# A change to a kernel

A Trainium2 kernel in raw Bass. Each change is traced through the code before it is run; then its result is given, and at the end why.

## The inputs

From the reference program:

~~~python
D_MODEL = 1024
BATCH = 1
SEQ = 512
DEPTH = 2
GRID_W = 64
CTX_LEN = 256
D_MIX = D_MODEL
D_FOURIER = D_MIX // 2
FOURIER_GROUPS = 8
FOURIER_GW = D_FOURIER // FOURIER_GROUPS
D_MLSTM = D_MIX - D_FOURIER
MLSTM_HEADS = 4
MLSTM_HD = D_MLSTM // MLSTM_HEADS
N_GATE = 4 * MLSTM_HEADS
D_IN = D_FOURIER + 2 * D_MLSTM + N_GATE
CONV_K = 3
CHUNK = 128
D_FF = 2816
N_MOD = 9
FFN_RES = 0.5
EPS = 1e-6
kernel_name = "hybrid_fourier_mlstm_macaron_dit"
_drawn_inputs = setup_inputs
def setup_inputs(seed: int = 0) -> dict:
    key = jax.random.key(seed)
    ks = jax.random.split(key, 20)
    nrm = lambda k, shape, s: jax.random.normal(k, shape, jnp.float32) * s
    forget_bias = jnp.linspace(3.0, 6.0, MLSTM_HEADS, dtype=jnp.float32)
    gb = nrm(ks[14], (DEPTH, 4, MLSTM_HEADS), 0.1)
    gb = gb + jnp.stack([jnp.zeros_like(forget_bias), forget_bias,
                         jnp.zeros_like(forget_bias), forget_bias])[None]
    return {
        "x": nrm(ks[0], (BATCH, SEQ, D_MODEL), 1.0),
        "c": nrm(ks[1], (BATCH, D_MODEL), 1.0),
        "ctx": nrm(ks[2], (BATCH, CTX_LEN, D_MODEL), 1.0),
        "c_ctx": nrm(ks[3], (D_MODEL,), 1.0),
        "w_ada": nrm(ks[4], (DEPTH, D_MODEL, N_MOD * D_MODEL), 0.5 * D_MODEL ** -0.5),
        "b_ada": nrm(ks[5], (DEPTH, N_MOD * D_MODEL), 0.02),
        "norm_w": 1.0 + nrm(ks[6], (DEPTH, 6, D_MODEL), 0.05),
        "w_ff_in": nrm(ks[7], (DEPTH, 2, D_MODEL, 2 * D_FF), D_MODEL ** -0.5),
        "w_ff_out": nrm(ks[8], (DEPTH, 2, D_FF, D_MODEL), D_FF ** -0.5),
        "w_in": nrm(ks[9], (DEPTH, D_MODEL, D_IN), D_MODEL ** -0.5),
        "w_fmix": nrm(ks[10], (DEPTH, FOURIER_GROUPS, FOURIER_GW, FOURIER_GW), FOURIER_GW ** -0.5),
        "conv_w": nrm(ks[11], (DEPTH, CONV_K, CONV_K, D_MLSTM), (CONV_K * CONV_K) ** -0.5),
        "conv_b": nrm(ks[12], (DEPTH, D_MLSTM), 0.02),
        "w_qkv": nrm(ks[13], (DEPTH, 3, MLSTM_HEADS, MLSTM_HD, MLSTM_HD), MLSTM_HD ** -0.5),
        "gate_b": gb,
        "mlstm_norm_w": 1.0 + nrm(ks[15], (DEPTH, D_MLSTM), 0.05),
        "w_out": nrm(ks[16], (DEPTH, D_MIX, D_MODEL), D_MIX ** -0.5),
    }
def setup_inputs(seed=0):
    import zlib
    import numpy as np
    out = dict(_drawn_inputs(seed))
    spreads = {}
    factors = {'conv_b': 3.072, 'mlstm_norm_w': 4.469}
    for name, (base, spread) in spreads.items():
        noise = np.random.default_rng([zlib.crc32(name.encode()), seed]).standard_normal(out[name].shape)
        drawn = base * np.exp(spread * noise) if base else spread * noise
        out[name] = __import__('jax').numpy.asarray(drawn.astype(out[name].dtype))
    for name, factor in factors.items():
        out[name] = (out[name] * factor).astype(out[name].dtype)
    return out
~~~

## The kernel

This version passes the check below. Parts that the changes do not touch are left out, as marked.

~~~python
from contextlib import ExitStack, contextmanager
import numpy as np
import concourse.bass as bass
from concourse import mybir
F32 = mybir.dt.float32
F32R = mybir.dt.float32r
BF16 = mybir.dt.bfloat16
ALU = mybir.AluOpType
ACT = mybir.ActivationFunctionType
AX_X = mybir.AxisListType.X
P = 128
D = 1024
KC = D // P
# ... lines 14 to 22 left out
SLOT = 2048
# ... lines 24 to 26 left out
START = 1
# ... lines 28 to 121 left out
def build(nc, x_in, w_ada0, w_ada_t, c_row_in, w_ff_in, w_ff_out, w_in, w_gates, w_out, w_qkv, cvec_in, gate_b_in,
          b_col_in, nw_col_in, nw_out_in, convw_in, convb_in, hn_w_in, fmix_in, dft_l_in, dft_c_in, dft_g_in, tri_in, x_out, gate_out_rows, nm_store, out):
    ctx = ExitStack()
    with ctx:
# ... lines 126 to 146 left out
        w_hi, w_lo = ([w_all[:, i, a, :] for i in range(2)] for a in range(2))
        acc = sb("acc", [P, 2, HB])
        junk = sb("junk", [P, D], BF16)
        silu_row = sb("silu_row", [P, 2, D])
# ... lines 151 to 302 left out
        S = {}
        for name in (
            "c_in silu_one row_spread x_late mod_made mod_act early_consts consts pool_consts ada0_used dve_consts "
            "c_late shift_mm shift_read shift_sb shift_cols scale_one xT_sb first_mod first_act first_hi first_lo "
            "w_raw0 w_raw1 w_hi w_lo w_used "
            "ada_raw ada_used c_row silu_row fin_read gate_cols row_mm gate_sb gate_st silu_c "
# ... lines 309 to 375 left out
        def mixer_act(act, sub, split_w, first_out, late_split, load_constants):
# ... lines 377 to 380 left out
            def evac(ch):
                n = n0 + ch // 2 + (1 if ch >= 4 else 0)
                act.wait_ge(S["w_used"], 2 * n + ch % 2 + 1 + START)
# ... lines 384 to 390 left out
            def conv_silu(h):
                act.wait_ge(S["conv"], 4 * m + h + 1)
                nc.scalar.activation(convT[:, h, :], convT[:, h, :], ACT.Silu).then_inc(S["conv_silu"], 1)
            def split(s):
                split_w(n0 + s, (n0 + s) % 2, KC * 16 if s == 2 else SLOT)
# ... lines 396 to 416 left out
            nc.scalar.activation(g_abs, g_abs, ACT.Exp, scale=-1.0).then_inc(S["g_exp"], 1)
# ... lines 418 to 444 left out
            def take(dst, src, scale, signal):
                nc.scalar.activation(dst, src, ACT.Copy, scale=scale).then_inc(S[signal], 1)
            def project(h, a):
                dst, b0 = ((qT, 2), (kT, 4), (ktok, 2), (vtok, 4))[a]
                act.wait_ge(S["qkv_mm"], 4 * (4 * m + h) + a + 1)
                for g in range(2):
# ... lines 451 to 457 left out
                    ins = nc.scalar.activation(to, src, ACT.Copy, scale=float(HD) ** -0.5 if a in (1, 2) else 1.0)
# ... lines 459 to 502 left out
        def mixer_dve(dve, own, sub, split_w, first_out):
# ... lines 504 to 509 left out
            def split(s):
                split_w(n0 + s, (n0 + s) % 2, KC * 16 if s == 2 else SLOT)
# ... lines 512 to 530 left out
            def gates_copy():
                dve.wait_ge(S["w_used"], 2 * (n0 + 3) + START)
# ... lines 533 to 685 left out
            dve.wait_ge(S["w_used"], 2 * (n0 + 7) + START)
# ... lines 687 to 718 left out
        def mixer_pe(pe, sub, turn_late, banks_free):
# ... lines 720 to 724 left out
            def chunk(ch, groups):
                n = n0 + ch // 2 + (1 if ch >= 4 else 0)
                pe.wait_ge(S["w_lo"], n + 1 + START)
# ... lines 728 to 730 left out
                lo = w_lo[n % 2][:].rearrange("p (k n) -> p k n", k=KC)
# ... lines 732 to 751 left out
            pe.wait_ge(S["w_lo"], n + 1 + START)
            hi = w_hi[n % 2][:, 0:KC * 16].rearrange("p (k j) -> p k j", k=KC)
            lo = w_lo[n % 2][:, 0:KC * 16].rearrange("p (k j) -> p k j", k=KC)
# ... lines 755 to 905 left out
                added(h, 0)
                dft(h)
                added(h, 1)
                maxima(h, 1)
                inter(h, 0)
                intra(h, 0)
                inter(h, 1)
                intra(h, 1)
            pe.wait_ge(S["comb"], 2 * HEADS * (m + 1))
        @block.sync
        def _(sp):
            loop = plain_loop(sp)
            def load(n, par, src, width=SLOT, split=None):
                if not isinstance(n, int) or n >= 2:
                    sp.wait_ge(S["w_lo"], n - 1 + START)
                dst = raw[par][:, 0:width] if split is None else raw[par][:].rearrange("p (c n) -> p c n", c=split)
                sp.dma_start(dst, src).then_inc(S[f"w_raw{par}"], 16)
            def unit(count, half, u):
                l, h = divmod(half, HALVES)
                sp.wait_ge(S["ada_used"], 2 * count + START)
                src = w_ada_t[l].rearrange("(h u) p k -> u p h k", u=4)[u, :, h, :]
                sp.dma_start(acc[:].rearrange("p a n -> p (a n)"), src).then_inc(S["ada_raw"], 16)
            def shift(k):
                sp.dma_start(shift_unit(k), w_ada0[k]).then_inc(S["shift_raw"][k], 16)
            def scale(k):
                sp.dma_start(scale_unit(k), w_ada_t[0, KC + k]).then_inc(S["scale_raw"][k], 16)
            def load_x(tiles, name):
                for t in tiles:
                    sp.dma_start(x[:, t, :], x_in[t]).then_inc(S[name], 16)
            def maxima_rows(sub):
                m = sub["mix"]
                sp.wait_ge(S["nm_hi"], m + 1)
                sp.wait_ge(S["nm_lo"], m + 1)
                sp.dma_start(nm_store.rearrange("a r n -> r a n"), hj_all[0:64, :, 0, 0:P].bitcast(F32)).then_inc(S["nm_st"], 16)
                sp.wait_ge(S["nm_st"], 16 * (m + 1))
                sp.wait_ge(S["w_used"], 2 * (sub["slot"] + 7) + START)
                for a in range(2):
                    rows = nm_store[a].rearrange("(d k h) n -> d h k n", d=2, h=HEADS)
                    for d, k0, k1, t0 in ((0, 2, 6, 0), (0, 0, 2, 4), (1, 0, 6, 0)):
                        src = rows[d, :, k0:k1, :] if d == 0 else rows[d, :, k1 - 1::-1, :]
                        p0 = 8 * a + 4 * d
                        dst = xn_lo[p0:p0 + 4, KC - 1, t0 * P:(t0 + k1 - k0) * P].bitcast(F32).rearrange("p (k n) -> p k n", n=P)
                        sp.dma_start(dst, src).then_inc(S["nm_in"], 16)
            sp.dma_start(cvec[:], cvec_in).then_inc(S["c_in"], 16)
            shift(0)
            sp.dma_start(x[:, 0, :], x_in[0]).then_inc(S["x_first"][0], 16)
            shift(1)
            for t in range(1, GT):
                sp.dma_start(x[:, t, :], x_in[t]).then_inc(S["x_first"][t], 16)
            for dst, src in ((b_col[:], b_col_in), (nw_col[:], nw_col_in)):
                sp.dma_start(dst, src).then_inc(S["early_consts"], 16)
            shift(2)
            shift(3)
# ... lines 959 to 971 stand in the diff
                sp.dma_start(dst, src).then_inc(S["consts"], 16)
            for sub in SUBS:
                l, j, n0 = sub["l"], sub["j"], sub["slot"]
                par0 = n0 % 2
                if sub["kind"] == "ffn":
                    for k in range(LEAD):
                        if n0 + k > 1:
                            load(n0 + k, (par0 + k) % 2, w_ff_in[l, j // 2, k])
                    w = w_ff_out[l, j // 2].rearrange("(s c p) n -> s p c n", c=2, p=P)
                    ahead = range(LEAD, FC + LEAD)
                    load(n0 + LEAD, (par0 + LEAD) % 2, w_ff_in[l, j // 2, 0])
                    for k in ahead:
                        if k + 1 in ahead:
                            load(n0 + k + 1, (par0 + k + 1) % 2, w_ff_in[l, j // 2, k + 1 - LEAD])
                        if k == LEAD and sub["fast"] and sub["st"]:
                            sp.wait_ge(S["xs"], sub["xn"])
                            for t in range(NT):
                                sp.dma_start(x_out[t], x[:, t, :]).then_inc(S["xs_out"], 16)
                        if k == FC + LEAD - 1:
                            load(n0 + sub["in_slots"], (par0 + sub["in_slots"]) % 2, w[0], split=2)
                        if sub["fast"] and k >= 2 * LEAD:
                            for what in sub["units_in"][k - 2 * LEAD]:
                                unit(*what)
                else:
                    src = w_in[l].rearrange("(k p) n -> p k n", p=P)
                    for s in range(7):
                        if s == 2:
                            load(n0 + 2, par0, w_gates[l], KC * 16)
                        else:
                            c0 = (D // 2, 3 * D // 4, 0, 0, D // 4, D, 5 * D // 4)[s]
                            load(n0 + s, (par0 + s) % 2, src[:, :, c0:c0 + 256], split=KC)
                    w = w_out[l].rearrange("(s c p) n -> s p c n", c=2, p=P)
                for g in range(len(sub["groups"])):
                    pb = (n0 + sub["in_slots"] + g * sub["k_slots"]) % 2
                    held = None
                    for s, n, par, what, st in out_steps(sub, g, loop, 0):
                        if sub["kind"] == "mix" or g or not isinstance(s, int) or s:
                            load(n, (pb + par) % 2, w[s], split=2)
                        if sub["fast"] and g == 0 and isinstance(s, int) and s == 1:
                            sp.wait_ge(S["prod"], 6 * ST * (sub["st"] + 1) - 1)
                            if sub["st"]:
                                sp.wait_ge(S["xs_out"], 16 * NT * sub["st"])
                            for t in range(NT):
                                sp.dma_start(x[:, t, :], (x_out if sub["st"] else x_in)[t]).then_inc(S["x_back"], 16)
                        if sub["kind"] == "mix" and g == 0 and s == 1:
                            maxima_rows(sub)
                        if held is not None:
                            unit(*held)
                        held = what
            for p_ in range(NTL):
                sp.wait_ge(S["x_new"], SUBS[-1]["y"] + p_ + 1)
                sp.dma_start(out[p_], x[:, p_, :]).then_inc(S["out_dma"], 16)
            sp.wait_ge(S["out_dma"], 16 * NTL)
        @block.gpsimd
        def _(pool):
# ... lines 1027 to 1082 left out
            def sums(sub, q, par, first=False, second=False):
# ... lines 1084 to 1087 left out
                if second:
                    pool.wait_ge(S["w_used"], 2 * (sub["slot"] + 2 * LEAD) + START)
# ... lines 1090 to 1098 left out
            pool.wait_ge(S["w_lo"], START)
            nc.gpsimd.tensor_tensor(w_lo[0][:, 0:SLOT], raw[0][:], w_hi[0][:, 0:SLOT].bitcast(F32), ALU.subtract).then_inc(S["w_lo"], 1)
# ... lines 1101 to 1116 left out
        def _(act):
            loop = plain_loop(act)
            def split_w(n, par, width=SLOT):
                if isinstance(n, int) and n >= N_SLOTS:
                    return
                act.wait_ge(S[f"w_raw{par}"], n * 8 + (16 - 8 * par))
                if not isinstance(n, int) or n >= 2:
                    act.wait_ge(S["w_used"], n * 2 - 2 + START)
                nc.scalar.activation(w_hi[par][:, 0:width], raw[par][:, 0:width], ACT.Copy).then_inc(S["w_hi"], 1)
            def hj(sub, g, c, hs, b):
# ... lines 1127 to 1133 left out
                act.wait_ge(S["w_used"], hs - 3 + START)
# ... lines 1135 to 1153 left out
            def prenorm_stat(xi, t, i):
                nc.scalar.activation(dummy, x[:, t, :], ACT.Square, scale=1.0 / 32,
# ... lines 1156 to 1158 left out
            def prenorm_scale(xi, t, i):
                act.wait_ge(S["rs2"], xi + 1)
                nc.scalar.activation(ys(i), x[:, t, :], ACT.Copy, scale=stat[:, i, 5:6]).then_inc(S["xs"], 1)
# ... lines 1162 to 1165 left out
            def mean_square(yi, i, src):
                nc.scalar.activation(dummy, src, ACT.Square, scale=1.0 / 32, accum_out=stat[:, i, 0:1]).then_inc(S["y_sq"], 1)
# ... lines 1168 to 1172 left out
            def square_y(sub, g, i):
# ... lines 1174 to 1176 left out
                else:
                    act.wait_ge(S["w_used"], 2 * n_end + START)
# ... lines 1179 to 1186 left out
            def to_mixer(prev, sub):
# ... lines 1188 to 1194 left out
                split_w(n0 + 1, (n0 + 1) % 2)
                late_scale(prev, sub, 1)
                late_split(prev, sub, 0)
                late_stat(prev, sub, 2)
                late_scale(prev, sub, 2)
            def load_constants(sub):
                l, j = sub["l"], sub["j"]
                if sub["kind"] == "mix":
                    act.wait_ge(S["xn_done"], sub["xn"])
                    act.dma_start(qkv_w, w_qkv[l].rearrange("a h d e -> d a h e")).then_inc(S["mix_const"], 16)
                    for dst, src in ((fmix_w, fmix_in[l]), (dft_g, dft_g_in), (tri, tri_in)):
                        act.dma_start(dst, src).then_inc(S["mix_const"], 16)
            def gate_store(sub, b):
                act.wait_ge(S["row_mm"], sub["gate"] + 1)
                if sub["fast"]:
                    act.wait_ge(S["h_done"], sub["proj"] + sub["in_slots"])
                if sub["y"]:
                    act.wait_ge(S["x_new"], sub["y"])
                rows = gate_row[0:2 * KC, 0, 0:P]
                nc.scalar.activation(rows, ps[0:2 * KC, b, 0:P], ACT.Copy).then_inc(S["gate_sb"], 1)
                act.wait_ge(S["gate_sb"], sub["gate"] + 1)
                act.dma_start(gate_out_rows, rows).then_inc(S["gate_st"], 16)
            def gate_load(sub):
                act.wait_ge(S["gate_st"], 16 * (sub["gate"] + 1))
                src = gate_out_rows.rearrange("(k s) p -> s k p", s=2)
                for s in range(2):
                    act.dma_start(gate_row[:, s, :].rearrange("q (k p) -> q k p", p=P), src[s:s + 1].to_broadcast([P, KC, P])).then_inc(S["gate_in"], 16)
            def first_out(sub):
                nb = sub["slot"] + sub["in_slots"]
                for c in range(2):
                    hj(sub, 0, c, 2 * nb + c, nb % 2 * 2 + c)
            act.dma_start(silu_row[0:1, 0], c_row_in[:, 0]).then_inc(S["c_row"], 16)
            act.wait_ge(S["c_in"], 16)
            nc.scalar.activation(silu_c[:], cvec[:], ACT.Silu).then_inc(S["silu_c"], 1)
            act.wait_ge(S["c_row"], 16)
            nc.scalar.activation(silu_row[0:1, 0], silu_row[0:1, 0], ACT.Silu).then_inc(S["silu_one"], 1)
            def turned_copy(t):
                act.wait_ge(S["xT"], t + 1)
                b = first_bank(t)
                nc.scalar.activation(xT_first[:, :, t * P:(t + 1) * P], ps[:, b:b + 2, :].rearrange("p b (c w) -> p (b c) w", w=P),
                                     ACT.Copy).then_inc(S["xT_sb"], 1)
            def first_stat(t):
                act.wait_ge(S["x_first"][t], 16)
                prenorm_stat(t, t, t)
            act.wait_ge(S["row_spread"], 1)
            nc.scalar.activation(silu_row[:, 0, :], psum_tile(1), ACT.Copy).then_inc(S["silu_row"], 1)
            act.wait_ge(S["pool_consts"], 2)
            first_stat(0)
            first_stat(1)
            prenorm_scale(0, 0, 0)
            first_stat(2)
            prenorm_scale(1, 1, 1)
            prenorm_scale(2, 2, 2)
            turned_copy(0)
# ... lines 1249 to 1256 stand in the diff
                part = xT_first[:, k, :]
# ... lines 1258 to 1265 stand in the diff
                    b, col, _, wd = part
                    ins = nc.scalar.activation(gate_out(sub, f, part), ps[:, s * 4 + b, col:col + wd], ACT.Silu)
                ins.then_inc(S["silu"], 1)
            def lead(prev, sub):
                n0, late = sub["slot"], sub["late"]
                par0, x0 = n0 % 2, sub["xn"] - late
                tiles = tiles_of(prev)[1] if prev else list(range(GT, NT))
                def stat_(i):
                    if prev and i < late:
                        act.wait_ge(S["x_new"], sub["y"] - late + i + 1)
                        prenorm_stat(x0 + i, tiles[i], i)
                def scale_(i):
                    if prev and i < late:
                        prenorm_scale(x0 + i, tiles[i], i)
                def split_(i):
                    if i < late:
                        prenorm_split(x0 + i, tiles[i], turn_bank((sub["l"], sub["j"]), i))
                if prev:
                    evacuate(prev, 1)
                split_w(n0 + 1, 1 - par0)
                stat_(0)
                stat_(1)
                scale_(0)
                scale_(1)
                gate_silu(sub, 0, n0, 0, 0, (0,))
                stat_(2)
                scale_(2)
                split_w(n0 + 2, par0)
                split_(0)
                split_(1)
                gate_silu(sub, 1, n0 + 1, 1, 1, (0,))
                split_w(n0 + 3, 1 - par0)
                split_(2)
                gate_silu(sub, 2, n0 + 2, 2, 0, (0,))
                split_w(n0 + 4, par0)
                gate_silu(sub, 3, n0 + 3, 3, 1, (0,))
            def late_turned(sub, i):
                act.wait_ge(S["xT"], GT + i + 1)
                act.wait_ge(S["mod_made"], 1 if i == 0 else 2)
                b = turn_bank((0, 0), i)
                for k in range(KC):
                    part = ps[:, b + k // 4, (k % 4) * P:(k % 4 + 1) * P]
                    s = 0 if i == 0 else 1
                    ins = nc.scalar.activation(part, part, ACT.Identity, scale=m_scale[:, k, s:s + 1], bias=m_shift[:, k, s:s + 1])
                ins.then_inc(S["mod_act"], 1)
                act.wait_ge(S["mod_act"], 1 if i == 0 else 2)
                act.sem_inc(S["modded"], 1)
            def first_lead(sub):
                tile = lambda i: (GT + i, GT + i, turn_bank((0, 0), i))
                act.wait_ge(S["x_late"], 16 * (NT - GT))
                prenorm_stat(GT, GT, GT)
                prenorm_stat(GT + 1, GT + 1, GT + 1)
                prenorm_scale(GT, GT, GT)
                split_w(2, 0)
# ... lines 1320 to 1324 left out
                split_w(3, 1)
# ... lines 1326 to 1329 left out
                split_w(4, 0)
# ... lines 1331 to 1342 left out
            def fast_in(sub):
                n0, st = sub["slot"], ST * sub["st"]
                par0, n1 = n0 % 2, n0 + 2 * LEAD
                for k, n, f, s in tail_steps(sub):
                    if k < 2 * LEAD - 1:
                        split_w(n + 1, (par0 + s + 1) % 2)
                    else:
                        act.wait_ge(S[f"w_raw{par0}"], n1 * 8 + (16 - 8 * par0))
                        act.wait_ge(S["w_used"], 2 * (n1 - 1) + START)
# ... lines 1352 to 1362 left out
                act.wait_ge(S["w_used"], 2 * n1 + START)
# ... lines 1364 to 1367 left out
                for q, s in fast_steps(sub, loop, 0):
# ... lines 1369 to 1386 left out
                    else:
                        split_w(n + 1, par0)
                    act.wait_ge(S["c11"], tq + 1)
                    nc.scalar.activation(fast_tmp(sub, 2 * s), fast_tmp(sub, 2 * s), ACT.Silu).then_inc(S["silu11"], 1)
# ... lines 1391 to 1397 left out
                    nc.scalar.activation(fast_tmp(sub, 2 * s + 1), fast_tmp(sub, 2 * s + 1), ACT.Silu).then_inc(S["silu"], 1)
                    if not last:
                        act.wait_ge(S["w_used"], n * 2 + 2 + START)
                        pair_hi(sub, 3, r)
            prev = None
            for sub in SUBS:
# ... lines 1404 to 1414 left out
                else:
                    to_mixer(prev, sub)
                    mixer_act(act, sub, split_w, first_out, lambda i: late_split(prev, sub, i), load_constants)
                for g in range(len(sub["groups"])):
# ... lines 1419 to 1429 left out
                    for s, n, par, what, st in out_steps(sub, g, loop, 0):
# ... lines 1431 to 1436 left out
                        if sub["kind"] == "ffn" or g or s:
                            split_w(n + 1, ahead)
# ... lines 1439 to 1458 left out
        def _(dve):
            own = Count(dve, S["dve"])
            dve.sem_inc(S["w_lo"], START)
            dve.sem_inc(S["ada_used"], START)
            def split_w(n, par, width=SLOT):
                if isinstance(n, int) and n >= N_SLOTS:
                    return
                dve.wait_ge(S["w_hi"], n + 1)
                if not isinstance(n, int) or n >= 2:
                    dve.wait_ge(S["w_used"], n * 2 - 2 + START)
                nc.vector.tensor_tensor(w_lo[par][:, 0:width], raw[par][:, 0:width], w_hi[par][:, 0:width].bitcast(F32),
                                        ALU.subtract).then_inc(S["w_lo"], 1)
            def hj(sub, g, c, q, hs, b):
# ... lines 1472 to 1474 left out
                dve.wait_ge(S["w_used"], hs - 3 + START)
                nc.vector.tensor_tensor(lo[:, 0:w], hidden(sub, g, c), hi[:, 0:w].bitcast(F32), ALU.subtract).then_inc(S["hj_lo"], 1)
            def unit(count, half, u):
# ... lines 1478 to 1481 left out
                for s in range(n_streams):
                    dve.wait_ge(S["ada_used"], count * 2 + (s + START))
                    ins = nc.vector.scalar_tensor_tensor(out=junk[:], in0=acc[:].rearrange("p a n -> p (a n)"), scalar=1.0,
                                                         in1=silu_row[:, s, :], op0=ALU.mult, op1=ALU.mult,
# ... lines 1486 to 1493 left out
            def finish_units(h, hl, units):
                dve.wait_ge(S["ada_used"], units * 2 + START)
# ... lines 1496 to 1551 left out
            def to_mixer(prev, sub):
# ... lines 1553 to 1559 left out
                split_w(n0 + 1, (n0 + 1) % 2)
# ... lines 1561 to 1563 left out
                prenorm_lo(x0 + 1, tiles[1], bank[1])
                prenorm_mod(x0 + 2, tiles[2], bank[2])
                prenorm_lo(x0 + 2, tiles[2], bank[2])
            def evacuate(sub, g):
                if sub["y"] + g * sub["groups"][0]:
                    dve.wait_ge(S["x_new"], sub["y"] + g * sub["groups"][0])
                if sub["fast"]:
                    dve.wait_ge(S["x_back"], 16 * NT * (sub["st"] + 1))
                dve.wait_ge(S["gate_in"], 32 * (sub["gate"] + 1))
                for i in range(sub["groups"][g]):
                    residual(sub, g, i)
            def first_out(sub):
                nb = sub["slot"] + sub["in_slots"]
                for c in range(2):
                    hj(sub, 0, c, sub["hj"] + c, 2 * nb + c, nb % 2 * 2 + c)
            parts = []
            def scale_part(k, s):
                dve.wait_ge(S["scale_raw"][k], 16)
                if parts:
                    dve.wait_ge(S["ada0_used"], len(parts))
                parts.append((k, s))
                nc.vector.scalar_tensor_tensor(out=junk[:], in0=scale_unit(k), scalar=1.0, in1=silu_row[:, s, :], op0=ALU.mult,
                                               op1=ALU.mult, accum_out=scale_sum[:, k, s:s + 1]).then_inc(S["ada0_used"], 1)
            def first_low(k):
                dve.wait_ge(S["first_hi"], k + 1)
                nc.vector.tensor_tensor(xn_lo[:, k, 0:GW], xT_first[:, k, :], xn_hi[:, k, 0:GW].bitcast(F32), ALU.subtract).then_inc(S["first_lo"], 1)
            turned = set()
            def shift_rows(i):
                dve.wait_ge(S["shift_mm"], 4 * i + 4)
                nc.vector.tensor_copy(shift_sb[:, i, :], ps[0:2, 6 + i, :]).then_inc(S["shift_sb"], 1)
            def shift_cols(i):
                if i in turned:
                    return
                turned.add(i)
                dve.wait_ge(S["shift_cols"], i + 1)
                bias = b_col[:, 4 * i:4 * i + 4].unsqueeze(2).to_broadcast([P, 4, 2])
                nc.vector.tensor_tensor(m_shift[:, 4 * i:4 * i + 4, :], ps[:, 6 + i, 0:8].rearrange("p (c s) -> p c s", s=2), bias,
                                        ALU.add).then_inc(S["shift_read"], 1)
                dve.wait_ge(S["shift_read"], i + 1)
            dve.wait_ge(S["early_consts"], 16 * 2)
            nc.vector.tensor_scalar(scale_bias, b_col[:, KC:2 * KC], 1.0, None, ALU.add).then_inc(S["scale_one"], 1)
            for t in range(GT):
                prenorm_rs(t, t)
            dve.wait_ge(S["silu_row"], 1)
            dve.wait_ge(S["scale_one"], 1)
            shift_rows(0)
            for k in range(KC):
                scale_part(k, 0)
                dve.wait_ge(S["ada0_used"], len(parts))
                own.link(nc.vector.scalar_tensor_tensor(out=scale_col[:, k, 0:1], in0=scale_sum[:, k, 0:1], scalar=scale_bias[:, k:k + 1],
                                                        in1=nw_col[:, 0, 0, k:k + 1], op0=ALU.add, op1=ALU.mult))
                shift_cols(k // 4)
# ... lines 1616 to 1626 stand in the diff
            for name in ("modded", "xn_hi", "xn_done"):
                dve.sem_inc(S[name], GT)
            def gate_mul(sub, k, f, s, groups):
                dve.wait_ge(S["silu"], k + (sub["proj"] + 1))
                for part in in_parts(sub, groups):
                    b, col, _, wd = part
                    hd = gate_out(sub, f, part)
                    ins = nc.vector.tensor_tensor(hd, hd, ps[:, s * 4 + b + 1, col:col + wd], ALU.mult)
                ins.then_inc(S["h_done"], 1)
            def lead(prev, sub):
                n0, late = sub["slot"], sub["late"]
                par0, x0 = n0 % 2, sub["xn"] - late
                tiles = tiles_of(prev)[1] if prev else list(range(GT, NT))
                def rs_(i):
                    if prev and i < late:
                        prenorm_rs(x0 + i, i)
                def mod_(i):
                    if i < late:
                        prenorm_mod(x0 + i, tiles[i], turn_bank((sub["l"], sub["j"]), i))
                def lo_(i):
                    if i < late:
                        prenorm_lo(x0 + i, tiles[i], turn_bank((sub["l"], sub["j"]), i))
                if prev:
                    evacuate(prev, 1)
                split_w(n0 + 1, 1 - par0)
                rs_(0)
                rs_(1)
                mod_(0)
                rs_(2)
                mod_(1)
                gate_mul(sub, 0, 0, 0, (0,))
                split_w(n0 + 2, par0)
                lo_(0)
                lo_(1)
                gate_mul(sub, 1, 1, 1, (0,))
                mod_(2)
                split_w(n0 + 3, 1 - par0)
                lo_(2)
                gate_mul(sub, 2, 2, 0, (0,))
                split_w(n0 + 4, par0)
# ... lines 1667 to 1672 stand in the diff
                prenorm_rs(GT + 1, GT + 1)
                split_w(2, 0)
                gate_mul(sub, 0, 0, 0, (0,))
                gate_mul(sub, 1, 1, 1, (0,))
                for k in range(3, 5):
                    scale_part(k, 1)
                prenorm_rs(GT + 2, GT + 2)
                for k in range(5, KC):
                    scale_part(k, 1)
                dve.wait_ge(S["ada0_used"], 2 * KC)
                own.link(nc.vector.tensor_tensor(scale_col[:, :, 1], scale_sum[:, :, 1], scale_bias, ALU.add))
                nc.vector.tensor_tensor(m_scale[:, :, 1], scale_col[:, :, 1], nw_col[:, 0, 0, :], ALU.mult).then_inc(S["mod_made"], 1)
                dve.wait_ge(S["mod_made"], 2)
                dve.sem_inc(S["fin_read"], 4)
                split_w(3, 1)
                prenorm_lo(GT, GT, bank[0])
                prenorm_mod(GT + 1, GT + 1, bank[1])
                prenorm_lo(GT + 1, GT + 1, bank[1])
                gate_mul(sub, 2, 2, 0, (0,))
                split_w(4, 0)
                prenorm_lo(GT + 2, GT + 2, bank[2])
                gate_mul(sub, 3, 3, 1, (0,))
                dve.wait_ge(S["consts"], 16 * 6)
                dve.wait_ge(S["pool_consts"], 2)
                nc.vector.tensor_copy(ident_bf[:], ident[:])
                nc.vector.tensor_scalar(mask[:], tri, -1.0, -NEG, ALU.add, ALU.mult).then_inc(S["dve_consts"], 1)
            def t_add(sub, a, out, in0, in1, op):
                if a > 1:
                    dve.wait_ge(S["t_f"], 6 * sub["st"] + a - 1)
                nc.vector.tensor_tensor(t_raw(sub, out), in0, in1, op).then_inc(S["t_f"], 1)
            def t_lo(sub, i, a):
                hi, lo = t_block(sub, i)
                dve.wait_ge(S["t_hi"], 4 * sub["st"] + a)
                nc.vector.tensor_tensor(lo, t_raw(sub, {1: 0, 3: 2, 2: 3, 4: 1}[i]), hi.bitcast(F32), ALU.subtract).then_inc(S["t_lo"], 1)
            def pair_lo(sub, q, i, r, first=False):
                par0, tq = sub["slot"] % 2, q + ST * sub["st"]
                if i == 3:
                    dve.wait_ge(S["w_hi"], q + (sub["slot"] + 2 * LEAD + 1))
                else:
                    dve.wait_ge(S["q_hi"], tq * 3 + (i + 1))
                ins = nc.vector.tensor_tensor(pair_out(par0, i, 1), pair_raw(par0, i, raw[r], first),
                                              pair_out(par0, i, 0).bitcast(F32), ALU.subtract)
                ins.then_inc(S["w_lo" if i == 3 else "q_lo"], 1)
            def fast_in(sub):
                n0, st = sub["slot"], ST * sub["st"]
                par0, n1 = n0 % 2, n0 + 2 * LEAD
                dve.wait_ge(S["xn_done"], sub["xn"])
                for i in range(2):
                    hi, lo = x_block(sub, i, 1)
                    t_add(sub, i + 1, 2 + i, hi.bitcast(F32), lo.bitcast(F32), ALU.add)
                for k, n, f, s in tail_steps(sub):
                    if k < 2 * LEAD - 1:
                        split_w(n + 1, (par0 + s + 1) % 2)
# ... lines 1726 to 1746 left out
                for q in range(ST):
# ... lines 1748 to 1766 left out
                    else:
                        split_w(n + 1, par0)
# ... lines 1769 to 1777 left out
                    dve.wait_ge(S["w_used"], n * 2 + 2 + START)
# ... lines 1779 to 1785 left out
            for sub in SUBS:
# ... lines 1787 to 1796 left out
                else:
                    to_mixer(prev, sub)
                    mixer_dve(dve, own, sub, split_w, first_out)
# ... lines 1800 to 1802 left out
                for g in range(len(sub["groups"])):
# ... lines 1804 to 1814 left out
                    for s, n, par, what, st in out_steps(sub, g, own.loop, 0):
# ... lines 1816 to 1819 left out
                        if sub["kind"] == "ffn" or g or s:
                            split_w(n + 1, ahead)
# ... lines 1822 to 1836 left out
        def _(pe):
            loop = plain_loop(pe)
            mm = nc.tensor.matmul
            pe.sem_inc(S["w_used"], START)
            def project_in(sub, n, par, b, groups=(0, 1)):
                pe.wait_ge(S["w_lo"], n + 1 + START)
                hi = w_hi[par][:].rearrange("p (c k n) -> p k c n", k=KC, c=2)
                lo = w_lo[par][:].rearrange("p (c k n) -> p k c n", k=KC, c=2)
# ... lines 1845 to 1860 left out
            def fast_slot(sub, q, s):
# ... lines 1862 to 1879 left out
                pe.wait_ge(S["w_lo"], n + 1 + START)
# ... lines 1881 to 1883 left out
            def project_out(sub, g, s, n, par, q0, first, last):
                halves = [split_h(sub, 2 * par + c) for c in range(2)]
                hi = w_hi[par][:].rearrange("p (c n) -> p c n", c=2)
                lo = w_lo[par][:].rearrange("p (c n) -> p c n", c=2)
                pe.wait_ge(S["w_lo"], n + 1 + START)
# ... lines 1889 to 1911 left out
                        ins = part(i, c)
                    ins.then_inc(S["w_used"], 1)
            def gate_rows(sub, b):
                pe.wait_ge(S["gate_cols"], sub["gate"] + 1)
                if sub["gate"]:
                    pe.wait_ge(S["gate_sb"], sub["gate"])
                h = 6 * sub["j"] + 4
                nc.tensor.transpose(ps[0:2 * KC, b, 0:P], vecs[:, h:h + 2].rearrange("p a c s -> p (a c s)"), ident[:]).then_inc(S["row_mm"], 1)
            def turn(xi, i, rows, b=6, before=0):
                pe.wait_ge(S["xs"], xi + 1)
                if xi > before:
                    pe.wait_ge(S["xn_done"], xi - before)
                if rows:
                    pe.wait_ge(S["gate_sb"], rows)
                for c in range(KC):
                    ins = nc.tensor.transpose(ps[:, b + c // 4, (c % 4) * P:(c % 4 + 1) * P], ys(i)[:, c * P:(c + 1) * P], ident[:])
                ins.then_inc(S["xT"], 1)
            pe.wait_ge(S["pool_consts"], 2)
            def shift(k):
                pe.wait_ge(S["shift_raw"][k], 16)
                w = shift_unit(k)
                for kc in range(KC):
                    ins = mm(ps[0:2, 6 + k // 4, k % 4 * P:(k % 4 + 1) * P], silu_c[:, kc, :], w[:, kc, :], start=(kc == 0), stop=(kc == KC - 1))
                ins.then_inc(S["shift_mm"], 1)
            def shift_turn(i):
                pe.wait_ge(S["shift_sb"], i + 1)
                for u in range(4):
                    ins = nc.tensor.transpose(ps[:, 6 + i, 2 * u:2 * u + 2], shift_sb[:, i, u * P:(u + 1) * P], ident[0:2, 0:2])
                ins.then_inc(S["shift_cols"], 1)
            def first_part(n, k):
                hi = w_hi[n][:].rearrange("p (c k n) -> p k c n", k=KC, c=2)
                lo = w_lo[n][:].rearrange("p (c k n) -> p k c n", k=KC, c=2)
                pe.wait_ge(S["first_lo"], k + 1)
                if k == 0:
                    pe.wait_ge(S["w_lo"], n + 1 + START)
                for c in range(2):
                    for i, (w, xx) in enumerate(((hi, xn_hi), (hi, xn_lo), (lo, xn_hi))):
                        ins = mm(ps[:, 4 * n + c, 0:GW], w[:, k, c, :], xx[:, k, 0:GW], start=(k == 0 and i == 0), stop=(k == KC - 1 and i == 2),
                                 skip_group_check=True)
                if k == KC - 1:
                    ins.then_inc(S["w_used"], 2)
            pe.wait_ge(S["silu_one"], 1)
            for hf in range(2):
                ins = mm(ps[:, 2 + hf, :], ones[0:1, 0:1].to_broadcast([1, P]), silu_row[0:1, 0, hf * HB:(hf + 1) * HB], start=True, stop=True)
            ins.then_inc(S["row_spread"], 1)
            pe.wait_ge(S["silu_c"], 1)
            shift(0)
            shift(1)
            turn(0, 0, 0, first_bank(0), 0)
            shift(2)
            turn(1, 1, 0, first_bank(1), 1)
            shift(3)
            shift_turn(0)
# ... lines 1965 to 1978 stand in the diff
                     turn_bank((sub["l"], sub["j"]), i), min(i, 1))
            def banks_free(sub, k):
                if sub["y"]:
                    pe.wait_ge(S["gated"], sub["y"] - sub["late"] + min(k, sub["late"]))
            def first_lead(sub):
                turn_late(sub, 0)
                pe.wait_ge(S["h_done"], 1)
                project_in(sub, 2, 0, 0, (0,))
                turn_late(sub, 1)
                turn_late(sub, 2)
                pe.wait_ge(S["h_done"], 2)
                project_in(sub, 3, 1, 1, (0,))
                pe.wait_ge(S["xn_done"], sub["xn"])
            def lead(sub):
                n0, late, p0 = sub["slot"], sub["late"], sub["proj"]
                par0 = n0 % 2
                pe.wait_ge(S["xn_done"], sub["xn"] - late)
                banks_free(sub, 1)
                project_in(sub, n0, par0, 0, (0,))
                turn_late(sub, 0)
                if late > 1:
                    banks_free(sub, 2)
                    turn_late(sub, 1)
                banks_free(sub, late)
                project_in(sub, n0 + 1, 1 - par0, 1, (0,))
                if late > 2:
                    turn_late(sub, 2)
                pe.wait_ge(S["h_done"], p0 + 1)
                project_in(sub, n0 + 2, par0, 0, (0,))
                pe.wait_ge(S["h_done"], p0 + 2)
                project_in(sub, n0 + 3, 1 - par0, 1, (0,))
                pe.wait_ge(S["xn_done"], sub["xn"])
            for sub in SUBS:
                n0 = sub["slot"]
                par0 = n0 % 2
                if sub["kind"] == "ffn":
                    if sub["y"]:
                        lead(sub)
                    else:
                        first_lead(sub)
                    if sub["final"]:
                        gate_rows(sub, 2)
                    for k, n, f, s in tail_steps(sub):
                        pe.wait_ge(S["h_done"], k + (sub["proj"] - 1))
                        project_in(sub, n, (par0 + s) % 2, s, (1,))
                    if sub["final"]:
                        pe.wait_ge(S["gate_sb"], sub["gate"] + 1)
                    for q, s in fast_steps(sub, loop, 0):
                        fast_slot(sub, q, s)
                    pe.wait_ge(S["c11"], ST * (sub["st"] + 1))
                    pe.wait_ge(S["h_done"], sub["proj"] + sub["in_slots"] - (0 if sub["final"] else 1))
                else:
                    mixer_pe(pe, sub, turn_late, banks_free)
# ... lines 2032 to 2056 left out
def kernel(x, c, ctx, c_ctx, w_ada, b_ada, norm_w, w_ff_in, w_ff_out, w_in, w_fmix, conv_w, conv_b, w_qkv, gate_b,
# ... lines 2058 to 2088 left out
    arrays = {
# ... lines 2090 to 2093 left out
        "w_ff_in": np.ascontiguousarray(np.asarray(w_ff_in).reshape(DEPTH, 2, KC, P, 2, FC, P).transpose(0, 1, 5, 3, 4, 2, 6)
# ... lines 2095 to 2124 left out
~~~

## The check

Each version is built for the chip and then run in the instruction-level simulator with its race detector on. The run must end, and the outputs must be finite and agree with the reference within bounds. A version can fail by a data race, a semaphore race, a deadlock, NaN or inf, wrong values, a read of memory that it has not written, or a refusal by the build. The simulator fills memory that was never written with NaN and refuses most reads of bytes that still belong to an earlier tile.

## Change 1, to the kernel above

~~~diff
--- before.py
+++ after.py
@@ -959,13 +959,13 @@
             scale(0)
             load(0, 0, w_ff_in[0, 0, 0])
             scale(1)
+            scale(2)
+            shift(4)
+            load(1, 1, w_ff_in[0, 0, 1])
+            for k in range(5, KC):
+                shift(k)
             sp.dma_start(silu_row[:, 1, :], c_row_in[:, 1, :].to_broadcast([P, D])).then_inc(S["c_late"], 16)
-            scale(2)
-            for k in range(4, KC):
-                shift(k)
-            scale(3)
-            load(1, 1, w_ff_in[0, 0, 1])
-            for k in range(4, KC):
+            for k in range(3, KC):
                 scale(k)
             load_x(range(GT, NT), "x_late")
             for dst, src in ((nw_out[:], nw_out_in), (convw[:], convw_in), (convb[:], convb_in), (hn_w[:], hn_w_in), (tri, tri_in), (gate_b[:], gate_b_in)):
@@ -1249,8 +1249,6 @@
             split_w(0, 0)
             turned_copy(1)
             turned_copy(2)
-            act.wait_ge(S["c_late"], 16)
-            nc.scalar.activation(silu_row[:, 1, :], silu_row[:, 1, :], ACT.Silu).then_inc(S["silu_row"], 1)
             act.wait_ge(S["xT_sb"], GT)
             for k in range(KC):
                 act.wait_ge(S["first_mod"], k + 1)
@@ -1258,8 +1256,11 @@
                 nc.scalar.activation(part, part, ACT.Identity, scale=scale_col[:, k, 0:1], bias=m_shift[:, k, 0:1]).then_inc(S["first_act"], 1)
                 act.wait_ge(S["first_act"], k + 1)
                 nc.scalar.activation(xn_hi[:, k, 0:GW], part, ACT.Copy).then_inc(S["first_hi"], 1)
+                if k == 1:
+                    split_w(1, 1)
                 if k == 2:
-                    split_w(1, 1)
+                    act.wait_ge(S["c_late"], 16)
+                    nc.scalar.activation(silu_row[:, 1, :], silu_row[:, 1, :], ACT.Silu).then_inc(S["silu_row"], 1)
             def gate_silu(sub, k, n, f, s, groups):
                 act.wait_ge(S["w_used"], n * 2 + 2 + START)
                 for part in in_parts(sub, groups):
@@ -1616,11 +1617,11 @@
                 dve.sem_inc(S["first_mod"], 1)
                 if k:
                     first_low(k - 1)
+                if k == 2:
+                    dve.wait_ge(S["w_lo"], 1 + START)
+                    split_w(1, 1)
                 if k == 3:
                     shift_rows(1)
-                    dve.wait_ge(S["silu_row"], 2)
-                    scale_part(0, 1)
-                    split_w(1, 1)
             first_low(KC - 1)
             nc.vector.tensor_copy(m_scale[:, :, 0:1], scale_col[:, :, 0:1]).then_inc(S["mod_made"], 1)
             dve.wait_ge(S["first_lo"], KC)
@@ -1667,6 +1668,8 @@
                 gate_mul(sub, 3, 3, 1, (0,))
             def first_lead(sub):
                 bank = [turn_bank((0, 0), i) for i in range(GT)]
+                dve.wait_ge(S["silu_row"], 2)
+                scale_part(0, 1)
                 scale_part(1, 1)
                 prenorm_rs(GT, GT)
                 scale_part(2, 1)
@@ -1965,14 +1968,16 @@
             pe.wait_ge(S["xT_sb"], 1)
             turn(2, 2, 0, first_bank(2), 2)
             for k in range(KC):
-                if k < 4:
+                if k < 3:
                     shift(k + 4)
+                else:
+                    first_part(1, k - 3)
                 if k == 3:
                     shift_turn(1)
                 first_part(0, k)
-                if k > 3:
-                    first_part(1, k - 4)
-            for k in range(KC - 4, KC):
+                if k == 2:
+                    shift(7)
+            for k in range(KC - 3, KC):
                 first_part(1, k)
             def turn_late(sub, i):
                 turn(sub["xn"] - sub["late"] + i, i if sub["y"] else GT + i, sub["gate"],
~~~

### Trace

**Step 1, the hunks.**
1. Sync queue: order becomes scale(1), scale(2), shift(4), load(1,1), shift(5..7), the `silu_row[:, 1, :]` load, scale(3..7). Touches `shift_raw`, `scale_raw`, `w_raw1`, `c_late`, `raw[1]`.
2. ACT: the `c_late` wait and second Silu leave the place after `turned_copy(2)`.
3. ACT: `split_w(1, 1)` moves from k=2 to k=1; the Silu lands at k=2.
4. DVE loop: `split_w(1, 1)` moves from k=3 to k=2 behind a new `w_lo` wait; the `silu_row` wait and `scale_part(0, 1)` leave.
5. DVE `first_lead`: those two arrive at its top.
6. PE: shift(7) moves to the end of k=2; `first_part(1, k - 3)` starts at k=3, ahead of `shift_turn(1)`; the tail covers k=5..7. Banks 0, 1, 4, 5, 7.

**Step 2, DMA order.** Does any moved transfer meet a wait or share a counter? `load` waits only for n >= 2. `shift`, `scale` and the c_late line have none. Shifts 4 to 7 appear once each, scales 2 to 7 once each. `shift_raw[k]` and `scale_raw[k]` are per-k semaphores, so completion order across DMAs, which the Trainium skill (DMA: Bandwidth & Descriptors) says is not FIFO, cannot mislead a waiter. `w_raw1` gets its first 16 from load(1,1) alone; load(3) stands behind `w_lo` >= 3. None of these transfers was held by a wait on the queue before, so no lost hold exists.

**Step 3, second Silu on ACT.** At k=2 ACT waits `c_late` 16, whose DMA is issued without a wait. `silu_row` then goes from 1 to 2. The first increment comes from the Copy out of `psum_tile(1)`, earlier on ACT's FIFO. The printed readers of `silu_row[:, 1, :]` at startup are `scale_part(k, 1)`, all now in `first_lead` behind `dve.wait_ge(S["silu_row"], 2)`. The removed DVE use left with its wait and arrived with it.

**Step 4, ACT split of slot 1.** At k=1 ACT waits `w_raw1` >= 8+8 = 16, writes `w_hi[1]`, and raises `w_hi` to 2; `split_w(0, 0)` made it 1. n=1 needs no `w_used` wait. Did the old place order it after something more? The old one had `first_mod` 3 and the new one has 2, so DVE's `scale_part(2, 0)` may still be running. If scale_unit(2) lay in `w_hi[1]`, the old code's later `scale_part(2, 1)` would have read overwritten bytes too, so those bytes are separate.

**Step 5, DVE split of slot 1 and the `w_lo` count.** Can DVE's increment pass for Pool's? DVE's initial `sem_inc` gives 1. Pool waits START = 1, subtracts slot 0 and gives 2. PE's `first_part(0, 0)` waits 2. In the old code DVE's split sat behind `shift_rows(1)`, which waits `shift_mm` 8, hence PE's shift(7), hence `first_part(0, 0)`'s wait on 2. That chain no longer precedes the split at k=2. The new `dve.wait_ge(S["w_lo"], 1 + START)` is 2 and only Pool can deliver it, so 3 always means slot 1. The load of slot 2 also waits 2, so it too means that Pool has read `raw[0]`. The counter stays exact.

**Step 6, does the lost `shift_mm` chain protect bytes?** The old split wrote `w_lo[1]` after all eight shifts had been multiplied; now shift(6) and shift(7) may still be pending. Could `shift_unit(k)` lie in `w_lo[1]`? Its definition is left out. The printed lines show the old ACT write of `w_hi[1]` ordered after no shift 4 to 7, so at least the neighbouring half is free of them. For `w_lo[1]` the printed lines name no such overlap. It remains a small uncertainty.

**Step 7, cross-engine trips, k=0 to 2.** PE runs shift(4), `first_part(0,0)`, shift(5), `first_part(0,1)`, shift(6), `first_part(0,2)`, shift(7). `first_part(0,2)` needs `first_lo` 3, from `first_low(2)`, which DVE issues at k=3. DVE at k=2 does scale_part(2,0), `first_mod` to 3, `first_low(1)` (needs `first_hi` 2, raised by ACT at k=1 before its split), then waits `w_lo` 2 and `w_hi` 2. ACT reaches `w_hi` 2 without waiting on anything after `first_mod` 2. No loop.

**Step 8, k=3, the suspicious meeting.** DVE: scale_part(3,0), `first_mod` 4, `first_low(2)` (needs ACT k=2, which waits only `first_mod` 3), then `shift_rows(1)` waiting `shift_mm` 8. PE gets `first_lo` 3, finishes `first_part(0,2)` and shift(7), so the count is 8. PE then meets `first_part(1, 0)`, which waits `first_lo` 1 and `w_lo` 3. DVE raised the latter at k=2, before it blocked. Next `shift_turn(1)` waits `shift_sb` 2, which `shift_rows(1)` gives. Only afterwards does PE ask for `first_lo` 4 in `first_part(0, 3)`. DVE at k=4 passes `shift_cols(1)` on `shift_cols` 2 and then issues `first_low(3)`. The cycle is open.

**Step 9, k=7 and the tail.** The loop does `first_part(0,7)` (`w_used` 1 to 3) after `first_part(1,4)`, then the tail gives slot 1 parts 5, 6, 7 and `w_used` 5. Slot 1 parts are 0..4 and 5..7, each once; start at 0, stop at 7. `first_part(1, j)` waits `first_lo` j+1, below what slot 0 waits for. `w_used` 3 still means slot 0, so `gate_silu` for n=0 and the slot 2 split are sound.

**Step 10, PSUM.** Bank 7: shifts 4 to 7 are closed groups in separate columns, in PE order. DVE reads after 8, and `shift_turn(1)` writes after `shift_sb` 2. The removed gap between shift(7) and `shift_turn(1)` is covered by that wait. Banks 4 and 5 now get slot 1 one trip earlier. Could ACT still be copying a turned tile there? `first_lo` 1 follows `first_hi` 1, which follows ACT's wait `xT_sb` >= GT, so all three copies have finished. Each slot and column half has its own bank, so a start flag cannot clear another open group.

**Step 11, DVE accumulation order.** The `parts` list now holds the eight stream-0 entries first. Each `scale_part` waits `ada0_used` for the length before it, so `junk` is not overwritten early. In the loop the following wait is 1..8 and covers exactly its own sum. In `first_lead`, entries (0,1) to (7,1) make 16, and `dve.wait_ge(S["ada0_used"], 2 * KC)` precedes the read of `scale_sum[:, :, 1]`. Column 0 of stream 1 is therefore written. `own.link` calls are unchanged in number and order.

**Step 12, weighing.** No deadlock, miscounted wait or bank clash follows from the printed lines. The riskiest access is DVE's early write of `w_lo[1]` with its increment: the count is closed by `dve.wait_ge(S["w_lo"], 1 + START)`, while the placement of `shift_unit` is unseen. Should a fault exist, a data race on those bytes would be met first. The forecast is a pass.

Verdict before the run: it passes the check (chance of passing: 86 in 100).

### Result

The version passed the check. It also gave the right result on a Trainium2 chip.

## Why change 1 passed

A near version deadlocked:

~~~text
DeadlockException: Deadlock detected!
simulate(): machine quiescent with 58 timeline(s) still parked — deadlock:
  core 0 I-1454: parked on SemWait { wait: SyncWait { sync_type: semaphore, id: 118, ant_name: Some("s_first_mod"), wait_mode: sem_ge_imm, wait_value: Some(4), wait_reg: None }, receive_overhead_ns: 8 }
  core 0 I-4057: parked on SemWait { wait: SyncWait { sync_type: semaphore, id: 112, ant_name: Some("s_shift_mm"), wait_mode: sem_ge_imm, wait_value: Some(8), wait_reg: None }, receive_overhead_ns: 7 }
[cut]
~~~

From that version to this one:

~~~diff
--- before.py
+++ after.py
@@ -1621,7 +1621,6 @@
                     dve.wait_ge(S["w_lo"], 1 + START)
                     split_w(1, 1)
+                if k == 3:
                     shift_rows(1)
-                    dve.wait_ge(S["silu_row"], 2)
-                    scale_part(0, 1)
             first_low(KC - 1)
             nc.vector.tensor_copy(m_scale[:, :, 0:1], scale_col[:, :, 0:1]).then_inc(S["mod_made"], 1)
@@ -1670,4 +1669,6 @@
             def first_lead(sub):
                 bank = [turn_bank((0, 0), i) for i in range(GT)]
+                dve.wait_ge(S["silu_row"], 2)
+                scale_part(0, 1)
                 scale_part(1, 1)
                 prenorm_rs(GT, GT)
~~~

The easiest break was the meeting of DVE and PE around `shift_rows(1)`, which waits for `shift_mm` 8. PE issues its last `shift(7)` after `first_part(0, 2)`, which waits for `first_lo` 3. `first_low(2)` gives that count, and DVE issues it only at k=3. So `shift_rows(1)` must follow `first_low(2)`. The separate `if k == 3:` before `shift_rows(1)` keeps that order.

In the near version `shift_rows(1)` stands in the k=2 block, right after `split_w(1, 1)`. DVE holds there for `shift_mm` 8 with only `first_low(1)` issued, so `first_lo` stops at 2. PE waits for 3 and never reaches `shift(7)`. `first_mod` stops at 3. The message fits: I-4057 is parked on `s_shift_mm` 8 (DVE's `shift_rows(1)`) and I-1454 on `s_first_mod` 4 (ACT at its k=3). PE's own park on `first_lo` is not in the printed part of the message; it is likely among those cut.

The deciding rule is from the code: each engine runs its stream in order, so a wait must not stand ahead of the increment that its own producer needs. The second Silu and `scale_part(0, 1)` do not close this cycle, because the last thing ACT needs from DVE for that Silu is `first_mod` 3, which DVE raises before its k=2 block; its wait for `c_late` 16 is met by a DMA that no wait holds.

The trace in hindsight. The forecast was right. Step 8 decided it: at k=3 it puts `first_low(2)` before `shift_rows(1)` and follows `shift_mm` to 8, the order that the near version lacks. Step 7 prepared it.

Step 10 is false in "The removed gap between shift(7) and shift_turn(1)": the old code issued the two back to back at k=3, and the new code puts `first_part(1, 0)` between them. Its closing wait, `shift_sb` 2, holds.

Step 7 is false in "without waiting on anything after `first_mod` 2": ACT then waits for `first_act` 2 and `w_raw1` 16, both deliverable. Step 8 has the same slip in "which waits only `first_mod` 3": ACT also waits for `first_act` 3 before it raises `first_hi` to 3, and its own activation delivers that.

Step 9 is false in "below what slot 0 waits for" at the last part: `first_part(1, 7)` waits for `first_lo` 8, the same count as `first_part(0, 7)`. PE has already passed that wait, so the conclusion holds.

Step 6, and step 4 in part, rested on the left-out placement of `shift_unit` and `scale_unit`; the race-checked pass settles that doubt for the simulator, and the chip run gave the right result. Step 6 also names too few shifts: no printed wait on DVE's way to the split at k=2 covers shift(4) or shift(5) either.

To carry over. When a producer's last step stands behind a wait for a consumer's later product, as `shift(7)` behind `first_part(0, 2)`, check that the other engine issues that product before it waits for the producer's full count.
